# A change to a kernel

A Trainium2 kernel in raw Bass. Each change is traced through the code before it is run; then its result is given, and at the end why.

## The inputs

From the reference program:

~~~python
D_MODEL = 1024
BATCH = 1
SEQ = 256
DEPTH = 2
N_EVEN = (DEPTH + 1) // 2
N_ODD = DEPTH // 2
D_FF = 2816
N_MOD = 9
EPS = 1e-6
ATT_HEADS = 4
ATT_QK_DIM = 64
ATT_V_DIM = 2 * ATT_QK_DIM
QK_COLS = ATT_HEADS * 2 * ATT_QK_DIM
ATT_WIDTH = ATT_HEADS * ATT_V_DIM
Q_BLOCK = 128
POOL_WINDOWS = (2, 4, 8, 16)
POOL_GROUPS = len(POOL_WINDOWS)
POOL_WIDTH = D_MODEL // 2
POOL_GROUP_DIM = POOL_WIDTH // POOL_GROUPS
AB_IN_WIDTH = 2 * QK_COLS + ATT_WIDTH + POOL_WIDTH
MIX_WIDTH = ATT_WIDTH + POOL_WIDTH
CONV_WIDTH = D_MODEL
CONV_K = 3
DEPTH_2 = 1
ROPE_THETA = 500000.0
NORM_EPS = 1e-6
MLA_HEADS = 8
MLA_NOPE = 64
MLA_ROPE = 32
MLA_V = 64
KV_LORA = 4 * MLA_V
Q_LORA = 3 * KV_LORA
ATTN_Q_BLOCK = 128
MOBA_HEADS = 8
MOBA_HD = 64
MOBA_ROT = MOBA_HD // 4
MOBA_BLOCK = 256
MOBA_TOPK = 3
MOBA_Q_CHUNK = 32
N_GROUPS = 4
EXPERTS_PER_GROUP = 8
N_EXPERTS = N_GROUPS * EXPERTS_PER_GROUP
EXPERT_TOPK = 2
EXPERT_FF = 256
EXPERT_BLOCK = 256
IN_WIDTH = sum(IN_SPLITS)
def setup_inputs(seed=0):
    out = dict(first_inputs(seed))
    for name, value in second_inputs(seed + 1).items():
        if name != "x":
            out[name + "_2"] = value
    return out
def setup_inputs(seed=0):
    import zlib
    import numpy as np
    out = dict(_drawn_inputs(seed))
    spreads = {}
    factors = {'qk_norm_g': 3.026,
     'lambda_q1': 8.0,
     'attn_norm_2': 8.0,
     'q_norm_2': 8.0,
     'kv_norm_2': 8.0,
     'ffn_norm_2': 4.344,
     'b_router_group_2': 7.728,
     'b_router_expert_2': 8.0,
     'final_norm_2': 2.805}
    for name, (base, spread) in spreads.items():
        noise = np.random.default_rng([zlib.crc32(name.encode()), seed]).standard_normal(out[name].shape)
        drawn = base * np.exp(spread * noise) if base else spread * noise
        out[name] = jnp.asarray(drawn.astype(out[name].dtype))
    for name, factor in factors.items():
        out[name] = (out[name] * factor).astype(out[name].dtype)
    return out
~~~

## The kernel

This version passes the check below. Parts that the changes do not touch are left out, as marked.

~~~python
from contextlib import ExitStack
import numpy as np
import concourse.bass as bass
from concourse import mybir
F32 = mybir.dt.float32
F32R = mybir.dt.float32r
ALU = mybir.AluOpType
ACT = mybir.ActivationFunctionType
AX_X = mybir.AxisListType.X
P = 128
T = 256
D = 1024
KT = D // P
# ... lines 14 to 16 left out
NE = 32
NG = 4
EG = NE // NG
NMOD = 9
EPS = 1e-6
BIG = -3.0e38
# ... lines 23 to 28 stand in the diff
QL, KVL = 768, 256
C_Q, C_KV, C_KR = 0, QL, QL + KVL
C_QB = C_KR + MLA_ROPE
C_KB, C_VB = C_QB + 512, C_QB + 1024
C_GA, C_GB = C_QB + 1536, C_QB + 1536 + D
STAGES = [
# ... lines 35 to 58 left out
def constants():
    parts, at = [], {}
    def put(name, a):
        a = np.asarray(a, np.float32)
        full = np.zeros((P, a.shape[1]), np.float32)
# ... lines 64 to 67 left out
    put("ident", np.eye(P))
    put("ones", np.ones((P, P)))
    put("halves", (i[:, None] // 64 == i[None, :] // 64))
    moba = np.zeros((P, P))
# ... lines 72 to 76 left out
    mla = np.zeros((P, MLA_ROPE))
# ... lines 78 to 88 left out
    c, s = np.ones((P, T)), np.zeros((P, T))
# ... lines 90 to 95 left out
    c, s = np.ones((P, T)), np.zeros((P, T))
# ... lines 97 to 114 left out
def build(nc, a, const_dram, out):
# ... lines 116 to 119 left out
    with ctx:
# ... lines 121 to 127 left out
        def sem(name):
            if name not in sem_of:
                sem_of[name] = ctx.enter_context(nc.semaphore(name))
            return sem_of[name]
# ... lines 132 to 135 left out
        xT = sb("xT", [P, KT, T])
        hf = sb("hf", [P, KT, T])
# ... lines 138 to 149 left out
        root = sb("root", [P, 2 * T])
        rstd = sb("rstd", [P, 2 * T])
        swapped = exps[:, 0:2, 0:T]
        cst = sb("cst", [P, late_at])
        zeros = sb("zeros", [P, P], F32R)
# ... lines 155 to 180 left out
        ident, ones = c_("ident"), c_("ones")
# ... lines 182 to 223 left out
        ps = ctx.enter_context(nc.psum_tensor("ps", [P, 8, 512], F32))
# ... lines 225 to 260 left out
        def follows(j, ends, n):
            return j is None or not ends or j + n < EG
# ... lines 263 to 271 left out
        def unit_source(stage, u):
# ... lines 273 to 276 left out
            if stage == "mix1":
                if u < 12:
                    return kxn(a["w_in_c"][0], (D, 2 * D, 0)[u % 3] + (u // 3) * 256, 256)
# ... lines 280 to 287 left out
            if u == 11:
                return kxn(a["w_ukv_2"][0], 0, D)
# ... lines 290 to 297 left out
        def _(sp):
# ... lines 299 to 322 left out
            def ada_load(layer, v, r, n):
# ... lines 324 to 327 left out
                src = rows_[:, bass.ds(v * D, D)] if not isinstance(v, int) else rows_[:, v * D:(v + 1) * D]
# ... lines 329 to 331 left out
            def load(s, n, src, width=UW):
# ... lines 333 to 338 left out
                sp.dma_start(raw[s][:, 0:width].rearrange("p (k n) -> p k n", k=k), src).then_inc(landed[s], 16)
# ... lines 340 to 342 left out
            def chunk_loads(stage, wg, wu, wd, ada=None):
# ... lines 344 to 370 left out
                        quarters(1 - half, i + half)
                        down(i * 2 + 1 + half)
                for c in range(2 * looped + 1, NCH - 1):
                    pair(c + 1)
                    if c == 2 * nv - 1:
# ... lines 376 to 382 stand in the diff
            for v in range(2):
                vector_loads(v, (0, 1))
                load(v, 0, kxn((a["ffn_wg"], a["ffn_wu"])[v][0, 0], 0, CH))
                vector_loads(v, (2, 3))
            load(2, 0, a["ffn_wd"][0, 0][0:CH, :].rearrange("(k p) n -> p k n", p=P))
# ... lines 388 to 392 left out
            small(brout[:, 0:NG], a["b_router_group_2"].to_broadcast([P, NG]))
            small(brout[:, NG:NG + NE], a["b_router_expert_2"].rearrange("l g e -> l (g e)").to_broadcast([P, NE]))
# ... lines 395 to 403 left out
            for u in range(12):
                load_unit("mix0", u)
                if u in ADA_BEHIND:
                    vector_loads(*ADA_BEHIND[u])
# ... lines 408 to 414 left out
            def expert(e, parity, src_e=None):
                src_e = e if src_e is None else src_e
# ... lines 417 to 431 left out
            small(g_rows[:, :], a["final_norm_2"].rearrange("(o d) -> o d", o=1).to_broadcast([P, D]), "g_landed")
# ... lines 433 to 450 left out
        def _(pool):
# ... lines 452 to 457 left out
            pool.memset(zeros[:, :].bitcast(F32), 0.0).then_inc(sem("zeros_ready"), 1)
# ... lines 459 to 480 left out
        def _(pe):
            wait = Tally(pe)
            freed = {}
            def own(bank):
                if bank in freed:
                    pe.wait_ge(*freed.pop(bank))
            counts = {}
            def frees(bank, name):
                counts[name] = counts.get(name, 0) + 1
                freed[bank] = (sem(name), counts[name])
            def three(o, wh, wl, xh, xl, start, stop, shared=False):
                pe.matmul(o, wh, xh, start=start, stop=False, skip_group_check=shared)
                pe.matmul(o, wh, xl, start=False, stop=False, skip_group_check=shared)
                return pe.matmul(o, wl, xh, start=False, stop=stop, skip_group_check=shared)
# ... lines 495 to 510 left out
            def both_parts(s, k, m):
                o = ps[:, m, :]
                c = slice(k * 2 * P + m * P, k * 2 * P + (m + 1) * P)
                pe.matmul(o, whi[s][:, c], h_both[:, k, :, :], start=(k == 0), stop=False, skip_group_check=True)
                return pe.matmul(o[:, 0:T], wlo[s][:, c], hhi[:, k, :], start=False, stop=(k == KT - 1), skip_group_check=True)
# ... lines 516 to 530 left out
            def first_units(freed_by):
                slot_ready(0)
                own(0)
                first_two(second=lambda: (slot_ready(1), own(1)))
                for s in range(2):
                    frees(s, freed_by[s])
# ... lines 537 to 543 left out
            def linear(stage, u, freed_by=None, xh=hhi, xl=hlo, ready=None, b=None):
                s, b = u % 3, u % 2 if b is None else b
                slot_ready(s)
                own(b)
                feature_major(s, bank_pair(b), KT, P, xh, xl, ready=ready)
                if freed_by:
                    frees(b, freed_by)
            def token_major(stage, u, freed_by):
                s, b = u % 3, u % 2
                slot_ready(s)
                own(b)
# ... lines 555 to 564 left out
                frees(b, freed_by)
            wait("x_landed", 16)
            wait("const_landed", 16)
            for k in range(KT):
                for t in range(2):
                    mm = pe.transpose(ps[:, 2 + k // 2, (k % 2) * T + t * P:(k % 2) * T + (t + 1) * P],
                                      xin[:, t, k * P:(k + 1) * P], ident)
                if k % 2:
                    mm.then_inc(sem("xT_ready"), 1)
            wait("rows_landed", 16 * 17)
            pe.transpose(ps[:, 7, 0:NROWS], vrows[0:NROWS, :], ident[0:NROWS, 0:NROWS])
            for l in range(2):
                mm = pe.transpose(ps[:, 7, P + 72 * l:P + 72 * l + 72], brows[:, l, :], ident[0:72, 0:72])
            mm.then_inc(sem("vcols_ready"), 1)
# ... lines 579 to 602 stand in the diff
                if r == 0:
                    if not isinstance(v_before, int) or v_before > 0:
                        pe.wait_ge(sem("mod_ready"), v_before)
                for kk in range(2):
                    k = 2 * r + kk
                    for j in range(4):
                        mm = pe.matmul(ps[32 * j:32 * j + 32, 6, 0:T], cact[:, k:k + 1].to_broadcast([P, 32]),
                                       ada_raw[:, i, kk * D + j * T:kk * D + (j + 1) * T],
                                       start=(k == 0), stop=(k == KT - 1))
                mm.then_inc(ada_used[i], 1)
            def ada_turn(v):
                pe.wait_ge(sem("adarow_ready"), v + 1)
                for b in range(2):
                    mm = pe.transpose(ps[:, 6, T + b * P:T + (b + 1) * P], adarow[:, b * P:(b + 1) * P], ident)
                mm.then_inc(sem("adacol_ready"), 1)
                if isinstance(v, int):
                    freed[6] = (sem("mod_ready"), v + 1)
            def ada_reduce(v, n):
                pe.wait_ge(ada_used[1], v * 2 + 2)
                pe.wait_ge(sem("mod_ready"), v)
                for j in range(4):
                    mm = pe.matmul(ps[32 * j:32 * j + 32, 6, 0:T], ones[:, 0:32], adasum[:, j * T:(j + 1) * T],
                                   start=True, stop=True)
                mm.then_inc(sem("ada_reduced"), 1)
            def ada_half(v, half):
                for r in (2 * half, 2 * half + 1):
                    ada_quarter(r, 2 * v + half, v)
            def ada_vector(v):
                ada_half(v, 0)
                ada_half(v, 1)
# ... lines 633 to 639 stand in the diff
            ada_turn(1)
            def chunked(stage, layer_v=None, nv=5):
                b0, ch, count = first[stage], chunk0[stage], NCH
                def gate(c):
                    pe.wait_ge(split[0], c + b0[0] + 1)
# ... lines 645 to 682 left out
                for o in range(16):
                    pe.matmul(ps[:, 2 + o // 4, (o % 4) * P:(o % 4 + 1) * P], zeros[:, :], zeros[:, :], start=True, stop=True)
                pe.wait_ge(split[0], b0[0] + 1)
                own(7)
# ... lines 687 to 693 left out
                def pair(i, v=None):
                    for half in range(2):
# ... lines 696 to 698 left out
                        if v is not None and half:
                            ada_reduce(v, i + weighed[stage])
                        down(c, half)
                    if v is not None:
                        ada_turn(v)
                pairs = (count - 1) // 2
                if layer_v is None:
# ... lines 706 to 717 left out
            def column_sums(select, sources, n):
                own(7)
# ... lines 720 to 723 left out
                mm.then_inc(sem("stat_ready"), 1)
                frees(7, "stat_read")
# ... lines 726 to 728 left out
            def spread(parts, freed_by):
                own(7)
                wait("rs_ready")
                for rows_of, n in parts:
                    for c in range(4):
                        at, value = rows_of(c)
                        mm = pe.matmul(ps[at:at + n, 7, c * P:(c + 1) * P], value.to_broadcast([P, n]), ident, start=True, stop=True)
                mm.then_inc(sem("spread_ready"), 1)
                frees(7, freed_by)
# ... lines 738 to 740 left out
            def o_sums(j):
                wait("o_read")
                column_sums(ones[:, 0:1], (j,), 1)
            def o_spread(j):
                spread([(lambda c: (0, col_rs[:, 32 + 4 * j + c:33 + 4 * j + c]), P)], "o_normed")
            def scores(i, q, k):
                b = 2 + i % 4
                own(b)
                pe.matmul(ps[:, b, 0:P], q[:, 0:P], k[:, 0:P], start=True, stop=True)
                pe.matmul(ps[:, b, P:3 * P], q[:, P:2 * P], k[:, 0:2 * P], start=True, stop=True).then_inc(sem("scores_ready"), 1)
                frees(b, "exp_done")
            def probs_turn(e):
                own(7)
                wait("probs_ready")
                for j in range(3):
                    mm = pe.transpose(ps[:, 7, j * P:(j + 1) * P], exps[:, e, j * P:(j + 1) * P], ident)
                mm.then_inc(sem("turned"), 1)
                frees(7, "probsT_ready")
# ... lines 759 to 767 left out
            def unit_half(u, n, freed_by):
                s, b = u % 3, u % 2
                if n == 0:
                    slot_ready(s)
                    own(b)
# ... lines 773 to 781 left out
                if n == 1:
                    mm.then_inc(used[s], 1)
                    frees(b, freed_by)
            def head_values(h):
                if h % 2 == 0:
                    own(6)
                mm = values(h, ps[:, 6, (h % 2) * T:(h % 2 + 1) * T], [v0[:, t, h * P:(h + 1) * P] for t in range(2)])
                if h % 2:
                    mm.then_inc(sem("o_ready"), 1)
                    frees(6, "o_read")
            def open_bank(b):
                own(b)
                for o in range(4):
                    pe.matmul(ps[:, b, o * P:(o + 1) * P], zeros[:, :], zeros[:, :], start=True, stop=True)
            def output_part(s, b, k, xh, xl, last=False):
                for m in range(2):
                    c = slice(k * 2 * P + m * P, k * 2 * P + (m + 1) * P)
                    mm = three(ps[:, b, m * T:(m + 1) * T], whi[s][:, c], wlo[s][:, c], xh[:, k, :], xl[:, k, :],
# ... lines 800 to 806 stand in the diff
            unit_half(2, 1, "pool_in_ready")
            key_spread(0)
            unit_half(3, 0, "pool_in_ready")
            wait("qk_ready")
# ... lines 811 to 822 stand in the diff
            unit_half(6, 0, "v_ready")
            qk_sums()
            unit_half(6, 1, "v_ready")
            key_spread(1)
            unit_half(7, 0, "v_ready")
            wait("qk_ready")
# ... lines 829 to 836 left out
            for j, b in enumerate((0, 6)):
                own(b)
# ... lines 839 to 841 left out
                freed[b] = (sem("mix_split"), j + 1)
            o_sums(0)
            out_bank = {8: 2, 9: 3, 10: 1, 11: 0}
            def out_rows(u, ks, first_=False, last=False):
# ... lines 846 to 853 left out
                if last:
                    frees(b, "x_ready")
# ... lines 856 to 866 left out
            out_rows(10, (4, 5, 6, 7), first_=True)
            o_spread(1)
            out_rows(10, (0, 1))
            for u in (8, 9, 10):
                out_rows(u, (2, 3), last=True)
            linear("mix0", 11, "x_ready", mhi, mlo, b=out_bank[11])
# ... lines 873 to 890 stand in the diff
                wait("rope_in")
                if r == 0:
                    mm = pe.matmul(ps[64:96, b, 0:T], c_("swap_mla", slice(64, 96)), krope[64:96, :], start=True, stop=True)
                elif r < 5:
                    src = q0[:, 2 * (r - 1):2 * r, :] if r < 3 else k0[:, 2 * (r - 3):2 * (r - 2), :]
                    mm = pe.matmul(ps[:, b, :], c_("swap_moba"), src, start=True, stop=True)
# ... lines 897 to 900 left out
                frees(b, "rope_read")
            def latent_sums(j):
                wait("sq_done")
                b = 7 if j < 3 else 6
                if j in (0, 3):
                    own(b)
                for n in range(2):
                    mm = pe.matmul(ps[:, b, 0:T], ones, sq[:, j % 2, n * T:(n + 1) * T],
                                   start=(j in (0, 3) and n == 0), stop=(j >= 2 and n == 1))
                mm.then_inc(sem("sums_done"), 1)
                if j >= 2:
                    frees(b, "stat_read")
# ... lines 913 to 919 left out
            own(0)
            feature_major(1, [ps[0:MLA_Q, 0, 0:T]], KT, MLA_Q, hhi, hlo)
            frees(0, "rope_in")
# ... lines 923 to 939 left out
            for t in range(2):
                own(t)
# ... lines 942 to 946 left out
                frees(t, "ukv_v_read")
            mm.then_inc(used[2], 1)
            for u in UQ_UNITS:
                s, b = u % 3, u % 2
                slot_ready(s)
                own(b)
                feature_major(s, bank_pair(b, MLA_Q), QL // P, MLA_Q, mhi, mlo)
                frees(b, "rope_in")
# ... lines 955 to 970 left out
            for i in range(17):
                if i + 2 < 16:
                    head(i + 2)
                if i < 16:
                    u, n = 16 + i // 2, i % 2
                    if n == 0:
                        slot_ready(u % 3)
                        own(u % 2)
                    mm = one_tile(u % 3, n, bank_pair(u % 2)[n])
                    if n == 1:
                        mm.then_inc(used[u % 3], 1)
                        frees(u % 2, "evacuated")
                    probs_turn(i % 4)
                if i:
                    h = i - 1
                    if h % 2 == 0:
                        own(6)
# ... lines 988 to 991 left out
                    if h % 2:
                        frees(6, "o_split")
            wait("o_split", 8)
            for j in range(2):
                for which in range(2):
# ... lines 997 to 1000 left out
                    own(b)
                    own(b + 1)
                    feature_major(s, bank_pair(b) + bank_pair(b + 1), 4, P, mhi, mlo, k0_=4 * which)
                if j == 0:
                    for b in (2, 3):
                        freed[b] = (sem("mixed"), 1)
# ... lines 1007 to 1009 left out
            for half in range(2):
                wait("mixed_split")
                for u in (28, 29):
                    for k in range(4 * half, 4 * half + 4):
                        output_part(u % 3, 2 + u % 2, k, hhi, hlo, last=(k == KT - 1))
                    if half:
                        frees(2 + u % 2, "x_ready")
            def turn_pair(pr):
                pe.wait_ge(sem("x_ready"), 4 * norms[0] + pr + 1)
                for k in (2 * pr, 2 * pr + 1):
                    for t in range(2):
                        b, o = (4 + t, k * P) if pr < 2 else (4 + pr, t * T + (k % 2) * P)
                        mm = pe.transpose(ps[:, b, o:o + P], xT[:, k, t * P:(t + 1) * P], ident)
# ... lines 1023 to 1041 left out
            pe.matmul(ps[:, 1, 2 * NG:3 * NG], ones, hot[:, 0, :], start=True, stop=False)
            pe.matmul(ps[:, 1, 2 * NG:3 * NG], ones, hot[:, 1, :], start=False, stop=True).then_inc(sem("ranked"), 1)
# ... lines 1044 to 1074 left out
            def hidden_turn(e, p):
# ... lines 1076 to 1078 left out
                for k in range(2):
                    mm = pe.transpose(ps[:, 2, p * T + k * P:p * T + (k + 1) * P], dealt(hid2[:, p, :], k, 2), ident)
                mm.then_inc(sem("moe_turned"), 1)
            def out_of_hidden(e, p, g, j, ends):
# ... lines 1083 to 1087 left out
                for n in range(2):
                    for k in range(2):
                        hi, lo = (x[p][:, 0, k * P:(k + 1) * P] for x in (hidhi, hidlo))
                        c = slice(k * D + n * 512, k * D + (n + 1) * 512)
                        o = ps[:, 6 + n, :]
                        pe.matmul(o, hi, whi[s][:, c], start=(j == 0 and k == 0), stop=False, skip_group_check=True)
                        pe.matmul(o, hi, wlo[s][:, c], start=False, stop=False, skip_group_check=True)
                        mm = pe.matmul(o, lo, whi[s][:, c], start=False, stop=(j == EG - 1 and k == 1), skip_group_check=True)
# ... lines 1096 to 1132 left out
            for b in range(NG + 1):
                for t in range(2):
                    bank, o = (3, T) if b == NG else (4 + b // 2, (b % 2) * T)
                    mm = pe.transpose(ps[:, bank, o + t * P:o + (t + 1) * P], pick[:, t, b, :].bitcast(F32), ident)
# ... lines 1137 to 1159 left out
        def _(act):
            wait = Tally(act)
            turn = [0, 0, 0]
            def split_high(s, n, width=UW):
# ... lines 1164 to 1166 left out
                act.activation(whi[s][:, 0:width], raw[s][:, 0:width], ACT.Copy).then_inc(high[s], 1)
            def refill(s):
                n = turn[s]
                if n < len(widths[s]):
                    split_high(s, n, widths[s][n])
# ... lines 1172 to 1178 stand in the diff
                act.activation(lam[:, 6:7], eps, ACT.Sqrt).then_inc(sem("table_in"), 1)
                for pr in range(4):
                    if pr < len(slots):
# ... lines 1182 to 1188 stand in the diff
            def norm_high(shift):
                for k in range(KT):
                    wait("t_ready")
                    if shift is None:
                        copy(hhi[:, k, :], hf[:, k, :]).then_inc(sem("h_high"), 1)
                    else:
                        act.activation(hhi[:, k, :], hf[:, k, :], ACT.Identity, bias=shift[:, k:k + 1]).then_inc(sem("h_high"), 1)
            eps = lam[:, 7:8]
            stats = [0]
            wait("vcols_done")
# ... lines 1199 to 1205 stand in the diff
            refill(2)
            def chunked(stage):
                b0, ch, count = first[stage], chunk0[stage], NCH
                def gate_low_part(c):
                    act.wait_ge(used[0], c + b0[0] + 1)
# ... lines 1211 to 1247 left out
            norm()
# ... lines 1249 to 1252 left out
            def exps_of(i, rs=None):
                wait("negmax_ready")
                e, b = i % 4, 2 + i % 4
                r0, r1 = (rs[:, 0:1], rs[:, 1:2]) if rs is not None else (1.0, 1.0)
# ... lines 1257 to 1262 left out
            def o_out(j):
                wait("o_ready")
                act.activation(sq[:, j, :], ps[:, 6, :], ACT.Square)
                copy(hf[:, 2 * j:2 * j + 2, :], pair(6)).then_inc(sem("o_read"), 1)
            def column_roots(o, n, width):
                wait("stat_ready")
                act.activation(col_root[:, o:o + n], ps[:, 7, 0:n], ACT.Sqrt, bias=eps[:, 0:1], scale=1.0 / width).then_inc(sem("stat_read"), 1)
# ... lines 1270 to 1284 left out
            def o_high(j):
                wait("o_normed")
                copy(mhi[:, 2 * j:2 * j + 2, :], hf[:, 2 * j:2 * j + 2, :]).then_inc(sem("mix_high"), 1)
# ... lines 1288 to 1317 left out
            norm((2, 0, 1))
# ... lines 1319 to 1321 left out
            norm()
# ... lines 1323 to 1325 left out
            norm()
            norm_high(mod(1, 3))
            refill(2)
            for u in range(12):
# ... lines 1330 to 1336 left out
                if u % 3 == 2:
                    j = u // 3
                    wait("y_done")
                    copy(mhi[:, 2 * j:2 * j + 2, :], hf[:, 2 * j:2 * j + 2, :]).then_inc(sem("mix_high"), 1)
# ... lines 1341 to 1347 left out
            def latent_high(j):
                wait("latent_normed")
                sl = slice(0, 6) if j == 0 else slice(6, 8)
                copy(mhi[:, sl, :], hf[:, sl, :]).then_inc(sem("latent_high"), 1)
            for u in range(11):
# ... lines 1353 to 1368 left out
                if u == 4:
                    wait("sums_done")
                    act.activation(root[:, 0:T], ps[:, 7, 0:T], ACT.Sqrt, bias=eps, scale=1.0 / QL).then_inc(sem("stat_read"), 1)
                if u == 5:
                    wait("sums_done")
                    act.activation(root[:, T:2 * T], ps[:, 6, 0:T], ACT.Sqrt, bias=eps, scale=1.0 / KVL).then_inc(sem("stat_read"), 1)
# ... lines 1375 to 1412 left out
            for j in range(2):
# ... lines 1414 to 1416 left out
                copy(hhi[:, 4 * j:4 * j + 4, :], hf[:, 4 * j:4 * j + 4, :]).then_inc(sem("mixed_high"), 1)
# ... lines 1418 to 1430 left out
            act.activation(roots_, totals, ACT.Sqrt, bias=eps[:, 0:1], scale=1.0 / D).then_inc(sem("token_roots"), 1)
# ... lines 1432 to 1532 left out
            act.activation(roots_, totals, ACT.Sqrt, bias=eps[:, 0:1], scale=1.0 / D).then_inc(sem("token_roots"), 1)
# ... lines 1534 to 1539 left out
        def _(dve):
# ... lines 1541 to 1547 left out
            def split_low(s, n, width=UW):
                dve.wait_ge(high[s], n + 1)
                dve.tensor_tensor(wlo[s][:, 0:width], raw[s][:, 0:width], whi[s][:, 0:width].bitcast(F32),
                                  ALU.subtract).then_inc(split[s], 1)
            def refill(s):
                n = turn[s]
                if n < len(widths[s]):
                    split_low(s, n, widths[s][n])
                    turn[s] += 1
            def stt(o, i0, s, i1, op0=ALU.mult, op1=ALU.add):
                return dve.scalar_tensor_tensor(out=o, in0=i0, scalar=s, in1=i1, op0=op0, op1=op1)
            link(dve.memset(lam[:, :], EPS))
            dve.memset(vrows[:, :], 0.0).then_inc(sem("rows_cleared"), 1)
            for pr in range(4):
                wait("xT_ready")
                dve.tensor_copy(xT[:, 2 * pr:2 * pr + 2, :], ps[:, 2 + pr, :].rearrange("p (n t) -> p n t", n=2)).then_inc(sem("x_ready"), 1)
# ... lines 1564 to 1574 left out
            def ada_rows(v):
                dve.wait_ge(ada_used[1], v * 2 + 2)
                dve.tensor_copy(adarow[:, :], ps[:, 6, 0:T]).then_inc(sem("adarow_ready"), 1)
# ... lines 1578 to 1580 left out
            def ada_weigh(v, n, quarters):
                for r in quarters:
                    i = r % 2
                    dve.wait_ge(ada_landed[i], v * 32 + (16 * (r // 2) + 16))
                    for kk in range(2):
                        k = 2 * r + kk
                        w, weight = ada_raw[:, i, kk * D:(kk + 1) * D], cact[:, k:k + 1]
# ... lines 1588 to 1596 left out
            def ada_mod(v):
                dve.wait_ge(sem("adacol_ready"), v + 1)
                src = ps[:, 6, T:2 * T].rearrange("p (b j r) -> p j b r", b=2, j=4)[:, :, :, 0]
                sl = bass.ds(v * KT, KT) if not isinstance(v, int) else slice(v * KT, (v + 1) * KT)
                dve.tensor_tensor(modv[:, sl].rearrange("p (j b) -> p j b", j=4), src,
                                  bada[:, sl].rearrange("p (j b) -> p j b", j=4), ALU.add).then_inc(sem("mod_ready"), 1)
            def root_inverse():
                wait("stat_read")
                link(dve.reciprocal(rstd[:, 0:T], root[:, 0:T]))
            root_inverse()
            refill(0)
            ada_rows(0)
            ada_mod(0)
            refill(1)
            ada_rows(1)
            ada_mod(1)
            def norm(gain, shift, scale=None, final=False, vectors=0, inverted=False, slot=None):
                if scale is not None:
# ... lines 1615 to 1626 stand in the diff
                        ins = dve.tensor_tensor(hlo[:, k, :], hf[:, k, :], hhi[:, k, :].bitcast(F32), ALU.subtract)
                    else:
                        ins = stt(hlo[:, k, :], hf[:, k, :], shift[:, k:k + 1], hhi[:, k, :].bitcast(F32), ALU.add, ALU.subtract)
                    ins.then_inc(sem("h_ready"), 1)
                for k in range(KT):
                    scaled(k)
                    if k and not final:
                        low(k - 1)
                if not final:
                    low(KT - 1)
            def ng(l, i):
                return col("norm_g", (l * 3 + i) * KT, KT)
            norm(ng(0, 0), mod(0, 0), mod(0, 1), vectors=2, inverted=True)
            refill(2)
            def chunked(stage, vec=None, nv=5):
# ... lines 1642 to 1661 left out
                def chunk(c, parity, down=True, j=None, turn=None, weigh=(), last=False):
# ... lines 1663 to 1670 left out
                    if turn is not None:
# ... lines 1672 to 1676 left out
                    if turn is not None:
                        ada_mod(turn + vec)
# ... lines 1679 to 1682 left out
                if vec is None:
# ... lines 1684 to 1703 left out
            def add_output(stage, scale=None, half=False, vectors=0):
                if half:
                    dve.wait_ge(sem("mod_ready"), vectors)
                    link(dve.tensor_scalar(ghalf[:, :], scale, 0.5, None, ALU.mult))
                    scale = ghalf
                for k in range(KT):
# ... lines 1710 to 1714 left out
                    if scale is None:
                        if k % 2 == 0:
                            continue
                        ins = dve.tensor_tensor(xT[:, k - 1:k + 1, :], ps[:, 2 + k // 2, :].rearrange("p (n t) -> p n t", n=2),
                                                xT[:, k - 1:k + 1, :], ALU.add)
                    else:
                        ins = stt(xT[:, k, :], src, scale[:, k:k + 1], xT[:, k, :])
                    if k % 2:
                        ins.then_inc(sem("x_ready"), 1)
            def add_units(stage, u0, gate):
                for j in range(4):
                    s, b = (u0 + j) % 3, (2, 3, 1, 0)[j] if stage == "mix0" else (u0 + j) % 2 + (2 if stage == "blk2" else 0)
                    dve.wait_ge(used[s], first[stage][s] + (u0 + j) // 3 + 1)
                    if gate is None:
                        dve.tensor_tensor(xT[:, 2 * j:2 * j + 2, :], ps[:, b, :].rearrange("p (n t) -> p n t", n=2),
                                          xT[:, 2 * j:2 * j + 2, :], ALU.add).then_inc(sem("x_ready"), 1)
                    else:
                        stt(xT[:, 2 * j, :], ps[:, b, 0:T], gate[:, 2 * j:2 * j + 1], xT[:, 2 * j, :])
                        stt(xT[:, 2 * j + 1, :], ps[:, b, T:2 * T], gate[:, 2 * j + 1:2 * j + 2], xT[:, 2 * j + 1, :]).then_inc(sem("x_ready"), 1)
# ... lines 1734 to 1736 left out
            add_output("ffn0", mod(0, 2), half=True, vectors=3)
            norm(ng(0, 1), mod(0, 3), mod(0, 4), vectors=5)
            refill(2)
            def mix_low(sl):
                wait("mix_high")
                dve.tensor_tensor(mlo[:, sl, :], hf[:, sl, :], mhi[:, sl, :].bitcast(F32), ALU.subtract).then_inc(sem("mix_split"), 1)
            def column_inverse(o, n):
                wait("stat_read")
                dve.reciprocal(col_rs[:, o:o + n], col_root[:, o:o + n]).then_inc(sem("rs_ready"), 1)
            def key_norm(j):
                wait("spread_ready")
                dst = k0[:, 2 * j:2 * j + 2, :]
                stt(dst, dst, qk_gain[:, 1:2], ps[:, 7, :].rearrange("p (n t) -> p n t", n=2), ALU.mult, ALU.mult).then_inc(sem("qk_ready"), 1)
            def o_norm(j):
                wait("spread_ready")
                dst = hf[:, 2 * j:2 * j + 2, :]
                stt(dst, dst, col("subln"), ps[:, 7, :].rearrange("p (n t) -> p n t", n=2), ALU.mult, ALU.mult).then_inc(sem("o_normed"), 1)
            qk_gain = col("qk_g", 0, 2)
            link(stt(qk_gain[:, 1:2], qk_gain[:, 0:1], 64 ** -0.5, qk_gain[:, 1:2], ALU.mult, ALU.mult))
            causal = c_("causal")
            def negative_max(i, rs=None):
# ... lines 1758 to 1760 left out
                link(dve.tensor_tensor(diag, diag, causal.rearrange("p (o n) -> p o n", o=1).to_broadcast([P, 2, P]), ALU.add))
                dve.tensor_reduce(negmax[:, e, 0:1], ps[:, b, 0:P], AX_X, ALU.max, negate=True)
                ins = dve.tensor_reduce(negmax[:, e, 1:2], ps[:, b, P:3 * P], AX_X, ALU.max, negate=True)
                if rs is not None:
# ... lines 1765 to 1767 left out
            def difference(h):
                e = (2 * h) % 4
                wait("exp_done", 2)
                link(dve.reciprocal(zinv[:, e:e + 2, :], zsum[:, e:e + 2, :]))
# ... lines 1772 to 1776 left out
                stt(pa[0], pb[0], zinv[:, e + 1, 0:1], pa[0])
                stt(pa[1], pb[1], zinv[:, e + 1, 1:2], pa[1]).then_inc(sem("probs_ready"), 1)
            def head_max(h):
                for i in (2 * h, 2 * h + 1):
                    negative_max(i, query_rs(i))
            refill(0)
            refill(1)
            column_inverse(0, 16)
            key_norm(0)
# ... lines 1786 to 1798 stand in the diff
            head_max(2)
            head_max(3)
            for j, b in enumerate((0, 6)):
                wait("mix_high")
                for g in range(2):
                    k = 2 * j + g
                    ins = stt(mlo[:, 4 + k, :], ps[:, b, g * T:(g + 1) * T], col("pool_scale", k), mhi[:, 4 + k, :].bitcast(F32),
# ... lines 1806 to 1817 left out
            norm(ng(0, 2), mod(0, 6), mod(0, 7), vectors=8)
            refill(2)
            chunked("ffn1", 8)
            add_output("ffn1", mod(0, 8), half=True, vectors=9)
            norm(ng(1, 0), mod(1, 0), mod(1, 1), vectors=11)
            refill(2)
            chunked("ffn2", 13)
            add_output("ffn2", mod(1, 2), half=True, vectors=12)
            norm(ng(1, 1), mod(1, 3), mod(1, 4), vectors=18)
            refill(2)
            link(dve.memset(vconv[:, :, 0:2], 0.0))
            for j in range(4):
# ... lines 1830 to 1837 left out
                for tap in range(3):
                    for m in range(2):
# ... lines 1840 to 1842 left out
                        else:
                            ins = stt(yconv[:, m, :], vconv[:, m, tap:tap + T], w, yconv[:, m, :])
# ... lines 1845 to 1847 left out
                dve.tensor_tensor(hf[:, 2 * j:2 * j + 2, :], yconv, ps[:, (u + 1) % 2, :].rearrange("p (n t) -> p n t", n=2),
# ... lines 1849 to 1852 left out
            norm(ng(1, 2), mod(1, 6), mod(1, 7), vectors=18, slot=0)
            chunked("ffn3")
            wait("small_landed", 16 * 9)
            link(dve.tensor_tensor(wrout[:, :, :], wrout[:, :, :],
                                   col("ffn_norm", 0, KT).rearrange("p (k o) -> p k o", o=1).to_broadcast([P, KT, NG + NE]), ALU.mult))
            add_output("ffn3", mod(1, 8), half=True, vectors=18)
            norm(col("attn_norm", 0, KT), None)
            refill(2)
            cos_b, sin_b, cos_a, sin_a = (c_(x) for x in ("cos_moba", "sin_moba", "cos_mla", "sin_mla"))
            def both(t, rows):
                return t[rows, :].rearrange("p (o t) -> p o t", o=1).to_broadcast([rows.stop - rows.start, 2, T])
            def rope(r):
# ... lines 1865 to 1868 left out
                if r == 0:
# ... lines 1870 to 1874 left out
                    dve.tensor_copy(kA[rows, :, :], krope[rows, :].rearrange("p (o t) -> p o t", o=1).to_broadcast([32, MLA_H, T])).then_inc(sem("roped"), 1)
# ... lines 1876 to 1887 left out
            def latent(j):
                wait("stat_read")
                sl = slice(j * T, (j + 1) * T)
                link(dve.reciprocal(rstd[:, sl], root[:, sl]))
                for k in range(*((0, 6) if j == 0 else (6, 8))):
                    g = col("q_norm", k) if j == 0 else col("kv_norm", k - 6)
                    ins = stt(hf[:, k, :], hf[:, k, :], g, rstd[:, sl], ALU.mult, ALU.mult)
                ins.then_inc(sem("latent_normed"), 1)
            def latent_low(j):
                wait("latent_high")
                sl = slice(0, 6) if j == 0 else slice(6, 8)
                dve.tensor_tensor(mlo[:, sl, :], hf[:, sl, :], mhi[:, sl, :].bitcast(F32), ALU.subtract).then_inc(sem("latent_split"), 1)
# ... lines 1900 to 1917 left out
            def normalised(i):
                e = i % 4
                wait("exp_done")
                link(dve.reciprocal(zinv[:, e, :], zsum[:, e, :]))
# ... lines 1922 to 1940 left out
            for j in range(2):
# ... lines 1942 to 1952 left out
                dve.tensor_tensor(hf[:, 4 * j:4 * j + 4, :], hf[:, 4 * j:4 * j + 4, :], gates[:, 1, 4 * j:4 * j + 4, :], ALU.add).then_inc(sem("mixed"), 1)
# ... lines 1954 to 1958 left out
            def token_rstd(pieces):
# ... lines 1960 to 1962 left out
                dve.reciprocal(rs, roots_).then_inc(sem("token_rs"), 1)
# ... lines 1964 to 2030 left out
            for k in range(KT):
# ... lines 2032 to 2034 left out
                stt(mlo[:, k, :], ps[:, k, T:2 * T], g, mhi[:, k, :].bitcast(F32), ALU.mult, ALU.subtract).then_inc(sem("gathered_split"), 1)
# ... lines 2036 to 2047 left out
            def expert_hidden(e, p):
# ... lines 2049 to 2052 left out
                stt(hid2[:, p, :], silu2[:, p, :], w, ps[:, p, CH:2 * CH], ALU.mult, ALU.mult).then_inc(sem("moe_hidden"), 1)
# ... lines 2054 to 2125 left out
            for t in range(2):
                o, x, g = weighed_by_g(t, 1)
                stt(o, x, rs[:, t:t + 1], g, ALU.mult, ALU.mult).then_inc(sem("out_late"), 1)
# ... lines 2129 to 2149 left out
~~~

## The check

Each version is built for the chip and then run in the instruction-level simulator with its race detector on. The run must end, and the outputs must be finite and agree with the reference within bounds. A version can fail by a data race, a semaphore race, a deadlock, NaN or inf, wrong values, a read of memory that it has not written, or a refusal by the build. The simulator fills memory that was never written with NaN and refuses most reads of bytes that still belong to an earlier tile.

## Change 1, to the kernel above

~~~diff
--- before.py
+++ after.py
@@ -23,6 +23,7 @@
 MASKED = -1.0e30
 LAM_INIT = 0.8 - 0.6 * 1.0
 UW = 2048
+TQ = T // 4
 MLA_H, MLA_NOPE, MLA_ROPE, MLA_V = 8, 64, 32, 64
 MLA_Q = MLA_NOPE + MLA_ROPE
 MOBA_H, MOBA_HD, MOBA_ROT = 8, 64, 16
@@ -376,7 +377,7 @@
                         quarters(1, nv - 1)
                     down(c)
                 last_down.append(lambda: down(NCH - 1))
-            ADA_BEHIND = {4: (7, (0, 1)), 5: (7, (2, 3))}
+            ADA_BEHIND = {2: (7, (0, 1)), 3: (7, (2, 3))}
             def vector_loads(v, quarters=(0, 1, 2, 3)):
                 for r in quarters:
                     ada_load(v // NMOD, v % NMOD, r, 2 * v + r // 2)
@@ -579,24 +580,41 @@
             wait("lam_prod")
             pe.matmul(ps[:, 7, 400:402], ones, lam[:, 0:2], start=True, stop=True).then_inc(sem("lam_sum"), 1)
             norms = [0]
-            def keep_clock(n, vectors):
-                if n:
-                    own(6)
-                    pe.wait_ge(sem("mod_ready"), vectors)
+            def keep_clock(n):
                 for _ in range(n):
-                    pe.matmul(ps[:, 6, T:2 * T], zeros[:, :], zeros[:, :].rearrange("p (o n) -> p o n", o=1).to_broadcast([P, 2, P]),
-                              start=True, stop=True)
-            def norm_sums(fill=0, vectors=0):
+                    pe.matmul(ps[:, 5, T:2 * T], zeros[:, :], zeros[:, :].rearrange("p (o n) -> p o n", o=1).to_broadcast([P, 2, P]),
+                              start=True, stop=True, skip_group_check=True)
+            def first_norm_sums():
+                norms[0] += 1
+                counts["x_ready"] = 4 * norms[0]
+                for k in range(KT):
+                    if k % 2 == 0:
+                        wait("sq_ready")
+                    mm = pe.matmul(ps[:, 7, 0:T], ones, hf[:, k, :], start=(k == 0), stop=(k == KT - 1))
+                mm.then_inc(sem("stat_ready"), 1)
+                frees(7, "stat_read")
+            def norm_sums(vectors, fill):
                 norms[0] += 1
                 counts["x_ready"] = 4 * norms[0]
                 own(7)
                 for k in range(KT):
                     if k % 2 == 0:
                         wait("sq_ready")
-                    mm = pe.matmul(ps[:, 7, 0:T], ones, hf[:, k, :], start=(k == 0), stop=(k == KT - 1))
+                    for j in range(4):
+                        mm = pe.matmul(ps[32 * j:32 * j + 32, 7, 0:TQ], ones[:, 0:32], hf[:, k, j * TQ:(j + 1) * TQ],
+                                       start=(k == 0), stop=(k == KT - 1))
                 mm.then_inc(sem("stat_ready"), 1)
                 frees(7, "stat_read")
-                keep_clock(fill, vectors)
+                keep_clock(8)
+                own(6)
+                pe.wait_ge(sem("mod_ready"), vectors)
+                wait("norm_rs")
+                for j in range(4):
+                    mm = pe.matmul(ps[:, 6, T + j * TQ:T + (j + 1) * TQ], ident[:, 32 * j:32 * j + 1].to_broadcast([P, P]), rstd[:, 0:TQ],
+                                   start=True, stop=True)
+                mm.then_inc(sem("norm_spread"), 1)
+                freed[6] = (sem("t_ready"), KT * norms[0])
+                keep_clock(fill)
             def ada_quarter(r, n, v_before=None):
                 i = r % 2
                 pe.wait_ge(ada_landed[i], (n + 1) * 16)
@@ -633,7 +651,7 @@
             wait("cact_ready")
             ada_half(0, 0)
             pe.wait_ge(sem("lam_exp"), 1)
-            norm_sums()
+            first_norm_sums()
             ada_half(0, 1)
             ada_turn(0)
             ada_vector(1)
@@ -800,7 +818,7 @@
                                False, last, shared=True)
                 if last:
                     mm.then_inc(used[s], 1)
-            norm_sums(30, 7)
+            norm_sums(7, 14)
             first_units(("sq_done", "sq_done"))
             unit_half(2, 0, "pool_in_ready")
             qk_sums()
@@ -811,12 +829,11 @@
             diff_scores(0)
             unit_half(3, 1, "pool_in_ready")
             diff_scores(1)
+            ada_vector(7)
             unit_half(4, 0, "sq_done")
-            ada_half(7, 0)
             unit_half(4, 1, "sq_done")
-            ada_half(7, 1)
+            ada_turn(7)
             unit_half(5, 0, "sq_done")
-            ada_turn(7)
             probs_turn(0)
             unit_half(5, 1, "sq_done")
             probs_turn(2)
@@ -873,18 +890,18 @@
             def outputs(stage, u0, ready=None):
                 for j in range(4):
                     linear(stage, u0 + j, "x_ready", mhi, mlo, ready if j == 0 else None)
-            norm_sums(18, 8)
+            norm_sums(8, 0)
             chunked("ffn1", 8)
-            norm_sums(18, 13)
+            norm_sums(13, 0)
             chunked("ffn2", 13)
-            norm_sums(30, 18)
+            norm_sums(18, 14)
             first_units(("evacuated", "v_done"))
             for u in range(2, 12):
                 linear("mix1", u, ("evacuated", "v_done", "y_done")[u % 3])
             outputs("mix1", 12, lambda k: wait("mix_split") if k % 2 == 0 else None)
-            norm_sums(18, 18)
+            norm_sums(18, 0)
             chunked("ffn3")
-            norm_sums(30, 18)
+            norm_sums(18, 14)
             def rope(r):
                 b = (7, 6)[r % 2]
                 own(b)
@@ -1172,7 +1189,7 @@
                     turn[s] += 1
             def copy(o, i, scale=1.0):
                 return act.activation(o, i, ACT.Copy, scale=scale)
-            def norm(slots=()):
+            def norm(slots=(), width=TQ):
                 if stats[0]:
                     act.wait_ge(sem("table_in"), stats[0])
                 stats[0] += 1
@@ -1182,7 +1199,7 @@
                         refill(slots[pr])
                     wait("x_ready")
                     act.activation(hf[:, 2 * pr:2 * pr + 2, :], xT[:, 2 * pr:2 * pr + 2, :], ACT.Square).then_inc(sem("sq_ready"), 1)
-                roots(D, T)
+                roots(D, width)
             def roots(width, n, b=7, o=0):
                 wait("stat_ready")
                 act.activation(root[:, o:o + n], ps[:, b, 0:n], ACT.Sqrt, bias=eps[:, 0:1], scale=1.0 / width).then_inc(sem("stat_read"), 1)
@@ -1199,7 +1216,7 @@
             act.activation(cact[:, :], col("c", 0, KT), ACT.Silu).then_inc(sem("cact_ready"), 1)
             wait("lam_sum")
             act.activation(lam[:, 2:4], ps[:, 7, 400:402], ACT.Exp).then_inc(sem("lam_exp"), 1)
-            norm()
+            norm(width=T)
             refill(0)
             refill(1)
             norm_high(mod(0, 0))
@@ -1615,12 +1632,16 @@
                     dve.wait_ge(sem("mod_ready"), vectors)
                     link(stt(gmod[:, :], scale, 1.0, gain, ALU.add, ALU.mult))
                     gain = gmod
+                factor = rstd[:, 0:T]
                 if not inverted:
-                    root_inverse()
-                if slot is not None:
-                    refill(slot)
+                    wait("stat_read")
+                    dve.reciprocal(rstd[:, 0:TQ], root[:, 0:TQ]).then_inc(sem("norm_rs"), 1)
+                    if slot is not None:
+                        refill(slot)
+                    wait("norm_spread")
+                    factor = ps[:, 6, T:2 * T]
                 def scaled(k):
-                    stt(hf[:, k, :], xT[:, k, :], gain[:, k:k + 1], rstd[:, 0:T], ALU.mult, ALU.mult).then_inc(sem("t_ready"), 1)
+                    stt(hf[:, k, :], xT[:, k, :], gain[:, k:k + 1], factor, ALU.mult, ALU.mult).then_inc(sem("t_ready"), 1)
                 def low(k):
                     wait("h_high")
                     if shift is None:
@@ -1786,13 +1807,13 @@
             refill(2)
             head_max(0)
             head_max(1)
+            ada_rows(7)
             difference(0)
             refill(0)
             difference(1)
+            ada_mod(7)
             refill(1)
-            ada_rows(7)
             refill(2)
-            ada_mod(7)
             column_inverse(16, 16)
             key_norm(1)
             refill(0)
~~~

### Trace

**Step 1. The hunks.**
1. `TQ = T // 4`, which is 64.
2. `ADA_BEHIND` moves vector 7's quarters (0, 1) from behind mix0 unit 4 to behind unit 2, and quarters (2, 3) from behind unit 5 to behind unit 3. It touches the sp queue order, `ada_raw`, `ada_landed` and `ada_used`.
3. `keep_clock` now writes bank 5. `first_norm_sums` keeps the old form. `norm_sums` sums in four partition quadrants of bank 7, then spreads `rstd` into bank 6 columns T:2T, with new semaphores `norm_rs` and `norm_spread`.
4. The first call becomes `first_norm_sums()`.
5. The mix0 call becomes `norm_sums(7, 14)`.
6. On PE, `ada_vector(7)` goes before `unit_half(4, 0)` and `ada_turn(7)` after unit 4.
7. The other `norm_sums` calls change.
8. ACT `norm` takes `width=TQ`; the first norm takes T.
9. DVE `norm` inverts 64 columns and reads its factor from PSUM.
10. On DVE, `ada_rows(7)` and `ada_mod(7)` move earlier.

**Step 2. Are the quadrant sums right?** `ps[32 * j:32 * j + 32, 7, 0:TQ]` with `start=(k == 0)` opens four interleaved groups in one bank. The Trainium skill's PSUM page clears bits per bank and 32-partition quadrant, so j=0 on partitions 0-31 does not disturb j=3 on 96-127. For k=0 all four start, at k=4 all four add, and at k=7 all stop. All 128 partitions of columns 0:64 are written, which is exactly what ACT reads with `roots(D, TQ)`: inside `roots` the scale is 1/D and n is 64. Closed.

**Step 3. Does the spread give each token its factor?** The stationary operand is column 32j of `ident` repeated 128 times, so every output partition m receives `rstd[32j, n]`, the factor of token 64j+n. It lands at column T+64j+n. The four pieces fill T:2T with single-matmul groups. The DVE read in `scaled` has `xT` in SBUF and one PSUM tensor, which is legal. Closed.

**Step 4. Do the new semaphores balance?** DVE norms that are not inverted: (0,1), (0,2), (1,0), (1,1), (1,2) and `attn_norm`, six increments of `norm_rs`. PE has six `norm_sums` calls: 7, 8, 13, 18, 18, 18. `freed[6] = (sem("t_ready"), KT * norms[0])` gives 16 on the first of them; `t_ready` stands at 8 from the first norm and gains 8. The counts agree. `mod_ready` 7 needs vectors 0 to 6, which DVE produces in ffn0's chunks before that norm.

**Step 5. Can bank 5 or bank 6 collide?** Bank 5 is read last by `add_output` at k=6, 7, then `x_ready`, ACT's square and the fourth `sq_ready`. `keep_clock(8)` follows the last of those waits, so it is ordered. Bank 6: `ada_quarter` has no `own(6)`, but `ada_vector(7)` follows units whose operands come from all eight `scaled` results. DVE's reads of the factor are finished by then. In ffn stages `ada_reduce` also follows work on the normalised input. No collision is visible.

**Step 6. Does the earlier ada traffic on sp still make progress?** The queue runs `load_unit("mix0", u)` and then `vector_loads(*ADA_BEHIND[u])`. New order: u0, u1, u2, ada quarters 0 and 1, u3, ada quarters 2 and 3, u4, u5 and so on. `ada_raw` has two slots, `i = r % 2`, so quarter 2 goes into the slot of quarter 0. The call passes `2 * v + r // 2`: 14 for quarters 0 and 1, and 15 for quarters 2 and 3. The body of `ada_load` is left out in part, but its slot argument and count match `ada_used[i]`, the only release of that slot. The fifteenth release of `ada_used[0]` comes from PE's `ada_quarter(0, 14, 7)`: `mm.then_inc(ada_used[i], 1)`. Without such a wait, quarter 2 would overwrite quarter 0 unread. So sp stops after u3 until PE executes the first half of `ada_vector(7)`, and u4 is not issued before then.

**Step 7. What must happen before PE reaches `ada_vector(7)`?** PE order: first units 0 and 1, units 2 and 3 by halves, `key_spread(0)`, `unit_half(3, 0)`, `wait("qk_ready")`, `diff_scores(0)`, `unit_half(3, 1)`, `diff_scores(1)`, `ada_vector(7)`. The first `qk_ready` comes from DVE's `key_norm(0)`.

**Step 8. What must DVE do before `key_norm(0)`?** After the mix0 norm DVE runs `refill(2)`, then:
`refill(0)`, `refill(1)`, `column_inverse(0, 16)`, `key_norm(0)`, `refill(2)`, `head_max(0)`.
Which units are these? Slot is u % 3. `unit_half(3, 0)` stands before the scores that `head_max(0)` reads, and only one `refill(0)` lies between the norm and `head_max(0)`, so that one is unit 3. The `refill(2)` after the norm is unit 2. The `refill(1)` that follows unit 3 is then unit 4, if unit 1 was split at the end of ffn0 with unit 0. The chunk lines are left out, but the first stage shows the same shape: `refill(0)` and `refill(1)` before its norm, `refill(2)` after. `refill(1)` calls `split_low`, which does `dve.wait_ge(high[s], n + 1)`; ACT raises `high[1]` only from `raw[1]`, after unit 4 has landed.

**Step 9. The ring.** DVE waits in `refill(1)` for unit 4. Unit 4's load stands on sp behind quarter 2 of vector 7. Quarter 2 needs slot 0 of `ada_raw`, released by PE's `ada_quarter(0, 14, 7)`. PE stands at `wait("qk_ready")`, which DVE raises in `key_norm(0)`, after `refill(1)`. Every queue is in order, so no schedule breaks it.

In the earlier version the block fell behind u5. Units 4 and 5 were already queued, and those are the ones refilled before `head_max(0)`. The first load held back was u6, refilled by DVE only after `difference(0)`, while PE reached `ada_half(7, 0)` through the scores and unit 4. That order has no ring.

**Step 10. The remaining places.** DVE's `ada_rows(7)` now stands before `difference(0)` and `ada_mod(7)` after `difference(1)`. PE's `ada_vector(7)` comes before unit 4, and `ada_turn(7)` before the probability turns, so these agree with each other. The slot 0 `refill` moved after the reciprocal needs only ACT's high part.

**Step 11. Weighing.** The norm rewrite holds up in layout, counts and bank order. The moved vector loads close a cycle among sp, PE and DVE in mix0, certain on every schedule if the omitted `ada_load` guards its slot. If it does not, a race on `ada_raw` would come instead; the count argument makes that unlikely. The forecast is a deadlock.

Verdict before the run: it deadlocks (chance of passing: 9 in 100).

### Result

The version deadlocked.

~~~text
DeadlockException: Deadlock detected!
simulate(): machine quiescent with 29 timeline(s) still parked — deadlock:
  core 0 I-11408: parked on SemWait { wait: SyncWait { sync_type: semaphore, id: 104, ant_name: Some("high1"), wait_mode: sem_ge_imm, wait_value: Some(13), wait_reg: None }, receive_overhead_ns: 7 }
  core 0 I-1659: parked on SemWait { wait: SyncWait { sync_type: semaphore, id: 143, ant_name: Some("stat_read"), wait_mode: sem_ge_imm, wait_value: Some(3), wait_reg: None }, receive_overhead_ns: 12 }
  core 0 I-221: parked on SemWait { wait: SyncWait { sync_type: semaphore, id: 117, ant_name: Some("ada_used0"), wait_mode: sem_ge_imm, wait_value: Some(15), wait_reg: None }, receive_overhead_ns: 0 }
[cut]
~~~

## Trying a fix

Step 9 found this ring. The printed waits, `ada_used0` at 15 and `high1` at 13, are its sp and DVE ends; `stat_read` at 3 likely places PE earlier, in `key_spread(0)`. The list is cut. Quarters (2, 3) must queue behind unit 5, also refilled before `head_max(0)`.

~~~diff
--- before.py
+++ after.py
@@ -378,5 +378,5 @@
                     down(c)
                 last_down.append(lambda: down(NCH - 1))
-            ADA_BEHIND = {2: (7, (0, 1)), 3: (7, (2, 3))}
+            ADA_BEHIND = {2: (7, (0, 1)), 5: (7, (2, 3))}
             def vector_loads(v, quarters=(0, 1, 2, 3)):
                 for r in quarters:
~~~

Units 3, 4 and 5 are now queued before the wait for `ada_used0` at 15. PE then reaches `ada_vector(7)` through four scores in banks 2 to 5, and DVE refills unit 6 only after `difference(0)`. Quarters (0, 1) need only releases from vector 6, due in ffn0. No count changes. The risk is a fault in the norm rewrite, such as a race on bank 5 or 6, that the deadlock hid; the printed orders make it the smaller possibility. Chance of passing: 82 in 100.

The patched version passed the check.

The run confirms that the ring is gone and that the norm rewrite passes with it; the patched version was not run on a chip. The patch cures the fault and gives up the earlier queueing of quarters (2, 3). "must queue behind unit 5" is not shown: `key_norm(0)` stands before unit 5's `refill(2)`, so behind unit 4 may do, untried. The four scores in banks 2 to 5 rest on the left-out `diff_scores`.

## Why change 1 failed

A load that waits for a slot's release holds back every later load on its in-order queue, so the release must not depend on any of those loads. This follows from the printed order of the queues. Before the change, unit 6 was the first load held back. The code shows a true cycle of waits, so a chip would hang too: the Trainium skill's page on debugging hangs lists an unsatisfiable set of semaphore waits as a cause.

The trace in hindsight. The forecast was right. Steps 6 to 9 decided it: the blocked quarter 2, unit 4 behind it, and the vector engine in `refill(1)`.

Step 9 says "PE stands at `wait("qk_ready")`". As the try notes, PE more likely stops earlier, in `key_spread(0)`. `stat_read` is raised by the scalar engine, so that engine likely also waits for unit 4, in its own `refill(1)`, and is part of the ring; its lines there are left out. The ring holds either way, because `key_norm(0)` stands behind the vector engine's `refill(1)`. Step 4 says vectors 0 to 6 come "in ffn0's chunks"; vectors 0 and 1 come before, by `ada_mod(0)` and `ada_mod(1)`. Step 5 says that `add_output` reads bank 5 last; before norm (0, 2) the last use is likely mix0's `scores`, which take banks 2 to 5, a case the step skips. Step 10 says the slot 0 `refill` moved after the reciprocal; it already stood after `root_inverse()`, and the change only puts it before `wait("norm_spread")`. The slips in steps 4, 5 and 10 do not bear on the ring.

Steps 6 and 8 rested on left-out lines, for the guard in `ada_load` and the unit behind each refill. The failing run shows the guard and fits unit 4 as the awaited load. The patched version passed, which agrees with the finding that the norm rewrite holds up.

To carry over. When loads that reuse a guarded slot move earlier on an in-order queue, find which loads then stand behind the blocked one, and check that the instruction releasing the slot does not itself depend on any of them, directly or through other engines.
